# A change to a kernel

A Trainium2 kernel in raw Bass. Each change is traced through the code before it is run; then its result is given, and at the end why.

## The inputs

From the reference program:

~~~python
D_MODEL = 1024
BATCH = 1
SEQ = 256
DEPTH = 2
HEAD_DIM = 64
GROUP_W = D_MODEL // 4
MIX_W = 4 * GROUP_W
DIFF_HEADS = GROUP_W // HEAD_DIM
DIFF_QK_DIM = HEAD_DIM // 2
CONV_W = GROUP_W
CONV_KERNEL = 31
GMLP_HEADS = GROUP_W // HEAD_DIM
GMLP_W = GROUP_W
CHUNK = 128
FOX_HEADS = GROUP_W // HEAD_DIM
FOX_W = GROUP_W
D_FF = ((8 * D_MODEL // 3 + 127) // 128) * 128
Q_BLOCK = 128
N_MOD = 9
EPS = 1e-6
NEG_INF = -1e30
DIFF_Q0 = 0
DIFF_K0 = DIFF_Q0 + DIFF_HEADS * 2 * DIFF_QK_DIM
DIFF_V0 = DIFF_K0 + DIFF_HEADS * 2 * DIFF_QK_DIM
CONV0 = DIFF_V0 + DIFF_HEADS * HEAD_DIM
GMLP0 = CONV0 + 2 * CONV_W
FOX_Q0 = GMLP0 + 2 * GMLP_W
FOX_K0 = FOX_Q0 + FOX_W
FOX_V0 = FOX_K0 + FOX_W
FOX_F0 = FOX_V0 + FOX_W
IN_COLS = FOX_F0 + FOX_HEADS
HG_HEADS = 4
HG_DK = 128
HG_DV = 128
HG_WIDTH = HG_HEADS * HG_DK
HG_CHUNK = 64
AT_HEADS = 8
AT_KV_HEADS = 2
AT_HEAD_DIM = 64
AT_WIDTH = AT_HEADS * AT_HEAD_DIM
AT_KV_WIDTH = AT_KV_HEADS * AT_HEAD_DIM
WINDOW = 128
ATT_BLOCK = 128
def setup_inputs(seed=0):
    out = dict(first_inputs(seed))
    for name, value in second_inputs(seed + 1).items():
        if name != "x":
            out[name + "_2"] = value
    return out
def setup_inputs(seed=0):
    import zlib
    import numpy as np
    out = dict(_drawn_inputs(seed))
    spreads = {}
    factors = {'diff_qk_g': 5.321,
     'diff_out_g': 3.071,
     'conv_b': 4.621,
     'conv_norm_g': 3.65,
     'conv_norm_b': 8.0,
     'gmlp_norm_g': 7.01,
     'gmlp_norm_b': 8.0,
     'fox_qk_g': 8.0}
    for name, (base, spread) in spreads.items():
        noise = np.random.default_rng([zlib.crc32(name.encode()), seed]).standard_normal(out[name].shape)
        drawn = base * np.exp(spread * noise) if base else spread * noise
        out[name] = __import__('jax').numpy.asarray(drawn.astype(out[name].dtype))
    for name, factor in factors.items():
        out[name] = (out[name] * factor).astype(out[name].dtype)
    return out
~~~

## The kernel

This version passes the check below. Parts that the changes do not touch are left out, as marked.

~~~python
from contextlib import ExitStack
import concourse.bass as bass
from concourse import mybir
ALU = mybir.AluOpType
ACT = mybir.ActivationFunctionType
AX = mybir.AxisListType
F32 = mybir.dt.float32
F32R = mybir.dt.float32r
BF16 = mybir.dt.bfloat16
I32 = mybir.dt.int32
U8 = mybir.dt.uint8
P = 128
EPS = 1e-6
NEG = -1e30
GELU_A = 0.044715
GELU_B = -2.0 * 0.7978845608028654
LAM_INIT = (0.8 - 0.6, 0.8 - 0.6 * 0.7408182206817179)
MAGIC = 1597463007.0
# ... lines 19 to 24 stand in the diff
    def __call__(self, ins):
        ins.then_inc(self.sem, 1)
        self.k += 1
        self.eng.wait_ge(self.sem, self.k)
def program(nc, x, c, ada_w, ada_b, norm_g, ffn1_w_in, ffn1_w_out, ffn2_w_in, ffn2_w_out, w_in, w_out,
            diff_qk_g, diff_lambda, diff_out_g, conv_w, conv_b, conv_norm_g, conv_norm_b, gmlp_norm_g,
            gmlp_norm_b, gmlp_ws, gmlp_bs, fox_qk_g, fox_fb, norm_gains_2, w_ffn1_gate_2, w_ffn1_up_2,
            w_ffn1_down_2, w_in_2, hgrn_lower_bounds_2, hgrn_head_gain_2, attn_sinks_2, w_branch_hgrn_2,
            w_branch_attn_2, w_out_2, w_ffn2_gate_2, w_ffn2_up_2, w_ffn2_down_2, out):
    LAYERS, D, NADA = ada_w.shape
    S = x.shape[1]
    KC = D // P
    DFF = ffn1_w_out.shape[1]
    GROUPS = DFF // 256
    UNIT = 2048
    LOADED = 64
    CONVK = conv_w.shape[1]
    FFN_UNITS = 3 * GROUPS
    UNITS = {("ffn", 0): FFN_UNITS, ("ffn", 1): FFN_UNITS, ("mix", 0): 15, ("mix", 1): 27}
    NU = [sum(UNITS[(p, b)] for p in PARTS) for b in range(2)]
    assert all(n % 3 == 0 for n in NU) and S == 256 and D == 1024 and LAYERS == 2
    with ExitStack() as ctx:
# ... lines 47 to 58 left out
        gain = sb("gain", [P, D])
# ... lines 60 to 63 left out
        rstat = sb("rstat", [P, 2, 4])
# ... lines 65 to 102 left out
        xs = u8[:, :].rearrange("p (a d) -> p a d", a=2)
        hid32 = u8[:, 0:512].rearrange("p (a f) -> p a f", a=2)
        prod = sq8[:, 0:512].rearrange("p (a f) -> p a f", a=2)
        rtmp = sq8[:, 0:1024].rearrange("p (f d) -> p f d", f=2)
        junk = sq8[:, 1024:2048].rearrange("p (f d) -> p f d", f=2)
        sig = sq8[:, 1536:2048].rearrange("p (a f) -> p a f", a=2)
# ... lines 109 to 161 left out
        ps = ctx.enter_context(nc.psum_tensor("ps", [P, 8, 512], F32))
        ACC, PVB, XT, HT, MB = 2, 5, 6, 6, 7
        def sem(name):
            return ctx.enter_context(nc.semaphore(name))
        raw_loaded = [sem(f"raw_loaded{i}") for i in range(3)]
        hi_done, lo_done, unit_used = sem("hi_done"), sem("lo_done"), sem("unit_used")
        x_loaded, c_loaded, out_stored = sem("x_loaded"), sem("c_loaded"), sem("out_stored")
        stage_loaded, smalls_loaded = sem("stage_loaded"), sem("smalls_loaded")
        ada0_loaded = [sem(f"ada0_loaded{i}") for i in range(3)]
        ada0_used = sem("ada0_used")
        adag_loaded, adag_used = sem("adag_loaded"), sem("adag_used")
        adam_loaded = [sem(f"adam_loaded{i}") for i in range(2)]
        adam_used = sem("adam_used")
        acc_zeroed, acc_init, accg_init = sem("acc_zeroed"), sem("acc_init"), sem("accg_init")
        mod_summed, mod_read = sem("mod_summed"), sem("mod_read")
        gate0_summed, gate0_read = sem("gate0_summed"), sem("gate0_read")
        gain_loaded, gate_loaded = sem("gain_loaded"), sem("gate_loaded")
        consts_ready, consts2_ready, dconsts_ready = sem("consts_ready"), sem("consts2_ready"), sem("dconsts_ready")
        ones_ready, bias_loaded = sem("ones_ready"), sem("bias_loaded")
        setup_turned, setup_kept = sem("setup_turned"), sem("setup_kept")
        dve_step, pe_step, act_step, pool_step = sem("dve_step"), sem("pe_step"), sem("act_step"), sem("pool_step")
        sp_waited, pool_waited, dve_waited = sem("sp_waited"), sem("pool_waited"), sem("dve_waited")
# ... lines 184 to 190 stand in the diff
        tail_turned, tail_hidh, tail_hid = sem("tail_turned"), sem("tail_hidh"), sem("tail_hid")
        diag_ready, diag_used = sem("diag_ready"), sem("diag_used")
        ms_ready, y_ready = sem("ms_ready"), sem("y_ready")
        z_copied = [sem("z_copied0"), sem("z_copied1")]
        mix_names = ("convsig", "conv_in", "conv_done", "foxqk_sq", "foxqk_r", "foxqk", "diffqk_sq", "diffqk",
                     "fx", "fl", "foxcum", "scores", "scores_read", "nmax", "probs", "pnorm", "pturned", "pt",
                     "pv", "outh", "o", "gu_sq", "gu_t", "gu_e", "gu", "lnv", "lny", "gv", "gmix", "dout_sq",
                     "gmixed", "cmean", "cvar_sq", "cexp", "cy", "dout", "craw",
                     "sq", "lam", "sigm", "silu", "hz", "hz1", "hz2", "hz3", "hz4", "ld", "le", "lx", "lmm", "sunk", "esink",
                     "hpv", "hsq", "gates", "branch", "mixed", "mixh", "hcum", "taken", "hgs", "hfin", "att_read")
        s = {n: sem(n) for n in mix_names}
        def cols8(w, l, at, n=256):
            return w.rearrange("l (c p) n -> l p c n", p=P)[l, :, :, at:at + n]
        def half4(w, l, half, at):
            v = w.rearrange("l (h c p) n -> (l h) p c n", c=4, p=P)
            return v[2 * l + half:2 * l + half + 1, :, :, bass.ds(at, 256)].rearrange("l p c n -> p (l c) n")
        def rows2(w, l, g, n):
            v = w.rearrange("l (g f p) n -> (l g) p f n", f=2, p=P)
            return v[bass.ds(l * n + g, 1)].rearrange("l p f n -> p (l f) n")
# ... lines 210 to 290 left out
        def _(sp):
# ... lines 292 to 298 left out
            def load(L, k, pieces, i=0):
                sp.wait_ge(lo_done, L.unit(k, i) + 1)
                sp.sem_inc(sp_waited, 1)
# ... lines 302 to 312 left out
            for L in layers():
                for kind, j, k0 in parts(L.b):
                    n, l = L.sub(j), L.l
                    m = n + 1 if n < 5 else 0
                    if kind == "ffn":
# ... lines 318 to 328 left out
                        def tile_of(two, odd, t):
                            q = 3 * odd + t
                            sp.wait_ge(adam_used, 24 * (m - 1) + 6 * two + (q + 1))
                            sp.sem_inc(sp_waited, 1)
# ... lines 333 to 336 left out
                        def group(i, two=None, odd=0):
                            tiles = m and two is not None
                            gu(k0 + 2, 0, i * 256 + 256, i)
                            if n == 0 and two is None and i == 0:
# ... lines 341 to 349 left out
                            if n == 0 and two is not None:
                                sp.wait_ge(adag_used, 2 * two + (odd + 1))
                                sp.sem_inc(sp_waited, 1)
# ... lines 353 to 367 left out
                    def tiles(i):
                        for q in (2 * i - 6, 2 * i - 5):
                            if 0 <= q < 24:
                                sp.wait_ge(adam_used, 24 * (m - 1) + q + 1)
                                sp.sem_inc(sp_waited, 1)
# ... lines 373 to 404 left out
            for a in range(2):
                sp.wait_ge(h_ready, 4 * (SUBS - 1) + 2 * a + 2)
# ... lines 407 to 442 left out
        def _(pe):
# ... lines 444 to 485 left out
            def turn_x(n, a, f):
                pe.wait_ge(xs_ready, 4 * n + 2 * a + f + 1)
                if a:
                    pe.wait_ge(x_ready, 4 * n + f + 1)
                for q in range(4):
                    ins = pe.matmul(ps[:, XT + f, q * P:q * P + P],
                                    xs[:, a, 512 * f + q * P:512 * f + q * P + P], ident[:, :], is_transpose=True,
                                    start=(q == 0), stop=True, skip_group_check=True)
                ins.then_inc(xt_done, 1)
            def rest_x(n, a, f):
                pe.wait_ge(xh_ready, 4 * n + 2 * a + f + 1)
                pe.matmul(ps[:, XT + f, :], minus[:, :], xh[:, 4 * f:4 * f + 4, a * P:a * P + P], start=False, stop=True,
                          skip_group_check=True).then_inc(rest_done, 1)
            def ffn(L, n, j, k0):
                g0, h0, m = L.ffn(j) * GROUPS, L.ffn(j) * (GROUPS - 1), (n + 1 if n < 5 else 0)
                def gate_up(k, a, half):
                    wh, wl = as4(whi, k % 3), as4(wlo, k % 3)
                    t = slice(a * P, a * P + P)
# ... lines 504 to 508 left out
                def gate_up_first(k, a, half, part):
                    wh, wl = as4(whi, k % 3), as4(wlo, k % 3)
                    t = slice(a * P, a * P + P)
# ... lines 512 to 522 left out
                def turn_last(a):
                    pe.wait_ge(h32_ready, 2 * (g0 + GROUPS - 1) + a + 1)
                    for f in range(2):
                        ins = pe.transpose(ps[:, HT + a, f * P:f * P + P],
                                           hid32[:, a, f * P:f * P + P], ident[:, :])
                    ins.then_inc(tail_turned, 1)
                def turn_hid(g):
                    pe.wait_ge(h32_ready, 2 * (g0 + g) + 2)
                    for f in range(2):
                        for a in range(2):
                            ins = pe.transpose(ps[:, HT, f * S + a * P:f * S + a * P + P],
                                               hid32[:, a, f * P:f * P + P], ident[:, :])
                    ins.then_inc(ht_done, 1)
                def down(k, a, fs=(0, 1), last=False):
                    wh, wl = as2(whi, k % 3), as2(wlo, k % 3)
                    t = slice(a * P, a * P + P)
# ... lines 539 to 541 left out
                            ah, al = lasth[:, 2 * a + f, :], lastl[:, 2 * a + f, :]
                        for b in range(2):
                            ins = tok3(ps[:, ACC + 2 * a + b, :], ah, al,
                                       wh[:, f, 512 * b:512 * b + 512], wl[:, f, 512 * b:512 * b + 512],
                                       skip_group_check=True)
                    return ins
                def zero_sums():
                    for b in range(4):
                        pe.matmul(ps[:, ACC + b, :], zerow[:, :], zerow[:, 0:1].to_broadcast([P, 512]), start=True,
                                  stop=True, skip_group_check=True)
                if n == 0:
                    pe.wait_ge(consts_ready, 1)
                    pe.wait_ge(minus_ready, 1)
                turn_x(n, 0, 0)
                split_ready(L, k0)
                gate_up_first(k0, 0, 0, 0)
                turn_x(n, 0, 1)
                gate_up_first(k0, 0, 0, 1)
                split_ready(L, k0 + 1)
                gate_up_first(k0 + 1, 0, 1, 0)
                gate_up_first(k0 + 1, 0, 1, 1).then_inc(gu_ready, 1)
                turn_x(n, 1, 0)
                if n:
                    zero_sums()
                gate_up_first(k0, 1, 0, 0)
                turn_x(n, 1, 1)
                gate_up_first(k0, 1, 0, 1).then_inc(unit_used, 1)
                if n == 0:
                    turn_setup()
                gate_up_first(k0 + 1, 1, 1, 0)
                gate_up_first(k0 + 1, 1, 1, 1).then_inc(unit_used, 1)
                if n == 0:
                    pe.wait_ge(setup_kept, 1)
                    zero_sums()
                def group(i, k, g, sums=None, last=False):
                    if not isinstance(i, int):
                        k, g = k0, i
                    ki = 0 if isinstance(i, int) else i
                    between = sums or (lambda q: None)
                    split_ready(L, k + 2, ki)
                    pe.wait_ge(h32_ready, 2 * (g0 + g) + 1)
                    gate_up(k + 2, 0, 0)
                    between(0)
                    pe.wait_ge(h32_ready, 2 * (g0 + g) + 2)
                    gate_up(k + 2, 1, 0).then_inc(unit_used, 1)
                    between(1)
                    turn_hid(g)
                    split_ready(L, k + 3, ki)
# ... lines 590 to 621 left out
            def scores(L, st, q, k, base, width, gates=False):
# ... lines 623 to 629 left out
                for r0 in sorted({base(h)[0] for h in range(4)}):
                    if last is not None:
# ... lines 632 to 713 left out
            def mix1(L, n, j, k0):
# ... lines 715 to 754 left out
                def branch(q, order):
                    wh, wl = as4(whi, (at + q) % 3), as4(wlo, (at + q) % 3)
                    split_ready(L, at + q)
                    for r, kcs in order:
                        for kc in kcs:
                            if q >= 2:
                                ah, al = xh[:, kc, :], xl[:, kc, :]
                            elif kc < 2:
# ... lines 763 to 770 left out
                def project(u, a):
# ... lines 772 to 775 left out
                    t = slice(a * P, a * P + P)
# ... lines 777 to 831 left out
            def mix0(L, n, j, k0):
# ... lines 833 to 857 left out
                def project(e, a):
# ... lines 859 to 861 left out
                    t = slice(a * P, a * P + P)
# ... lines 863 to 934 left out
        def _(act):
# ... lines 936 to 939 left out
            act.activation(condT[:, 1, :], condT[:, 0, :], ACT.Sigmoid).then_inc(act_setup, 1)
# ... lines 941 to 943 left out
                    act.activation(prm[:, t * P:t * P + n], ps[:, 3, t * P:t * P + n], ACT.Copy)
                act.activation(wsT[:, :, :].rearrange("p h t -> p (h t)"),
                               ps[:, 4:6, :].rearrange("p b n -> p (b n)"), ACT.Copy).then_inc(setup_kept, 1)
            def setup_exps():
                act.wait_ge(s["lam"], 1)
                act.activation(lamb[:, 4:8], lamb[:, 0:4], ACT.Exp)
                act.activation(lbt[:, 2:4, :], lbt[:, 0:2, :], ACT.Exp).then_inc(act_setup, 1)
            def setup_log():
                act.wait_ge(s["lam"], 2)
                act.activation(lbt[:, 5, :], lbt[:, 4, :], ACT.Ln).then_inc(act_setup, 1)
            def hi(L, k, i=0):
                act.wait_ge(raw_loaded[k % 3], LOADED * L.turn(k, i) + LOADED)
                act.wait_ge(unit_used, L.unit(k, i) + 1)
                if L.b == 0 and unit_form(L, k) == "F":
                    act.activation(as8(whi, k % 3)[:, :, 0:4], as8(raw, k % 3)[:, :, 0:4],
                                   ACT.Copy).then_inc(hi_done, 1)
                else:
                    act.activation(whi[:, k % 3, :], raw[:, k % 3, :], ACT.Copy).then_inc(hi_done, 1)
            def used(L, k, i=0):
# ... lines 963 to 968 stand in the diff
                if f == 0:
                    acc_ready(act, n, a)
                if a:
                    act.wait_ge(ysq_ready, 4 * (n - 6) + f + 1)
                    if n < SUBS - 1:
                        act.wait_ge(sq_ready, 4 * (n + 1) + f + 1)
                act.activation(junk[:, f, :], ps[:, ACC + 2 * a + f, :], ACT.Square, scale=scale,
                               accum_out=psq[:, 2 * a + f:2 * a + f + 1]).then_inc(ysq_ready, 1)
            def upper_x(n, a, f):
                act.wait_ge(xt_done, 4 * n + 2 * a + f + 1)
                act.activation(xh[:, 4 * f:4 * f + 4, a * P:a * P + P],
                               ps[:, XT + f, :].rearrange("p (c t) -> p c t", c=4), ACT.Copy).then_inc(xh_ready, 1)
            def lower_x(n, a, f):
                act.wait_ge(rest_done, 4 * n + 2 * a + f + 1)
                act.activation(xl[:, 4 * f:4 * f + 4, a * P:a * P + P],
                               ps[:, XT + f, :].rearrange("p (c t) -> p c t", c=4), ACT.Copy).then_inc(x_ready, 1)
            def boundary(n, L, k0):
                post = n - 1 if n > 6 else None
                scale = 1.0 / 32 if (n - 1) % 3 == 1 else 1.0 / 16
                if post is not None:
                    post_square(post, 0, 0, scale)
                    post_square(post, 0, 1, scale)
                if n == SUBS:
# ... lines 992 to 997 stand in the diff
                    post_square(post, 1, 0, scale)
                    post_square(post, 1, 1, scale)
                hi(L, k0 + 1)
                upper_x(n, 0, 0)
                if PARTS[n % 3] == "mix":
                    upper_x(n, 0, 1)
                    lower_x(n, 0, 0)
# ... lines 1005 to 1022 stand in the diff
                    upper_x(n, 1, 1)
                    lower_x(n, 1, 0)
                else:
                    lower_x(n, 1, 0)
                    upper_x(n, 1, 1)
                lower_x(n, 1, 1)
            def first():
                act.wait_ge(x_loaded, 16)
                for a in range(2):
                    for f in range(2):
                        if a:
                            act.wait_ge(sq_ready, f + 1)
                        act.activation(junk[:, f, :], h[:, a, 512 * f:512 * f + 512], ACT.Square, scale=1.0 / 32,
                                       accum_out=ssq[:, 2 * a + f:2 * a + f + 1]).then_inc(sq_ready, 1)
                L = layers()[0]
                hi(L, 0)
                for q in range(2):
                    act.wait_ge(mod_summed, q + 3)
                    act.activation(shift[:, 512 * q:512 * q + 512], ps[:, q, :], ACT.Copy).then_inc(mod_read, 1)
                upper_x(0, 0, 0)
                hi(L, 1)
                lower_x(0, 0, 0)
                upper_x(0, 0, 1)
                lower_x(0, 0, 1)
                for f in range(2):
                    upper_x(0, 1, f)
                    lower_x(0, 1, f)
                setup_kept_out()
            def summed(m, q):
                act.wait_ge(mod_summed, SUMS[m] + q + 1)
                if q < 2:
                    act.activation(shift[:, 512 * q:512 * q + 512], ps[:, sumb(m), :], ACT.Copy).then_inc(mod_read, 1)
                else:
                    act.activation(gate[:, m % 2, 512 * (q - 4):512 * (q - 4) + 512], ps[:, sumb(m), :], ACT.Copy,
                                   scale=1.0 if m % 3 == 1 else 0.5).then_inc(mod_read, 1)
            def gate0(q):
                act.wait_ge(gate0_summed, q + 1)
                act.activation(gate[:, 0, 512 * q:512 * q + 512], ps[:, MB, :], ACT.Copy,
                               scale=0.5).then_inc(gate0_read, 1)
            def ffn(L, n, j, k0):
                g0, h0, m = L.ffn(j) * GROUPS, L.ffn(j) * (GROUPS - 1), (n + 1 if n < 5 else 0)
                def sigmoid(g, a, k=0, i=0):
                    if a:
# ... lines 1066 to 1072 stand in the diff
                                   ACT.Copy).then_inc(hidh_ready, 1)
                def upper_last(a):
                    act.wait_ge(tail_turned, 2 * L.ffn(j) + a + 1)
                    act.activation(lasth[:, 2 * a:2 * a + 2, :],
                                   ps[:, HT + a, 0:S].rearrange("p (c t) -> p c t", c=2),
                                   ACT.Copy).then_inc(tail_hidh, 1)
                if n == 0:
                    hi(L, k0 + 2)
                sigmoid(0, 0)
                sigmoid(0, 1, k0 + 1)
                hi(L, k0 + 3)
                with act.Fori(0, GROUPS - 3) as i:
                    hi(L, k0 + 4, i)
                    upper(i)
                    hi(L, k0 + 5, i)
                    sigmoid(i + 1, 0)
                    sigmoid(i + 1, 1, k0 + 3, i)
                    hi(L, k0 + 6, i)
                g = GROUPS - 3
# ... lines 1092 to 1117 left out
                if n < SUBS - 1:
                    hi(L, k + 9)
                upper_last(1)
            def rs(st, e, y, ms):
                act.wait_ge(ms_ready, e + 1)
                st(act.activation(y, ms, ACT.Ln, bias=epsc[:, 0:1]))
                act.activation(y, y, ACT.Exp, scale=-0.5).then_inc(y_ready, 1)
# ... lines 1125 to 1143 left out
            def mix1(L, n, j, k0):
# ... lines 1145 to 1149 left out
                def decay(n):
# ... lines 1151 to 1153 left out
                    act.activation(e[:, :, 0:b], e[:, :, 0:b], ACT.Exp, scale=-1.0)
# ... lines 1155 to 1173 left out
                st(act.activation(u8h[0], u8h[0], ACT.Exp, scale=-1.0))
# ... lines 1175 to 1184 left out
                st(act.activation(sq8h[0], sq8h[0], ACT.Exp, scale=-1.0))
# ... lines 1186 to 1188 left out
                act.activation(sq8h[1], HQ[:, :, :].rearrange("p h t -> p (h t)"), ACT.Sigmoid).then_inc(s["sigm"], 1)
# ... lines 1190 to 1224 left out
                act.activation(u8h[0], HG[:, :, :].rearrange("p h t -> p (h t)"), ACT.Sigmoid).then_inc(s["sigm"], 1)
                copied(L, 14)
                gb = GA[:, 8:16, :].rearrange("p c t -> p (c t)")
                act.activation(gb, gb, ACT.Sigmoid).then_inc(s["gates"], 1)
# ... lines 1229 to 1246 left out
                act.activation(ga, ga, ACT.Sigmoid).then_inc(s["gates"], 1)
# ... lines 1248 to 1257 left out
            def mix0(L, n, j, k0):
# ... lines 1259 to 1271 left out
                act.activation(zt["cg"], zt["cg"], ACT.Sigmoid, scale=-GELU_B).then_inc(s["gu_e"], 1)
# ... lines 1273 to 1277 left out
                st(act.activation(w, w, ACT.Exp, scale=-1.0))
# ... lines 1279 to 1291 left out
                copy(7, ACT.Sigmoid)
# ... lines 1293 to 1310 left out
                act.activation(zt["dq"], zt["dq"], ACT.Sigmoid, scale=-GELU_B).then_inc(s["gu_e"], 1)
# ... lines 1312 to 1327 left out
                act.activation(zt["cg"], zt["ca"], ACT.Square, scale=2.0).then_inc(s["sq"], 1)
# ... lines 1329 to 1335 left out
                act.activation(zt["cg"], zt["ca"], ACT.Sigmoid).then_inc(s["cexp"], 1)
# ... lines 1337 to 1348 left out
            boundary(SUBS, None, 0)
        @block.vector
        def _(dve):
            tt, ts, stt = dve.tensor_tensor, dve.tensor_scalar, dve.scalar_tensor_tensor
# ... lines 1353 to 1369 left out
            def root(w, low, high, eps):
                m, y, t = w[:, 0:1], w[:, 1:2], w[:, 2:3]
                st(stt(m, low, eps, high, ALU.add, ALU.add))
                ts(y.bitcast(I32), m.bitcast(I32), -0.5, MAGIC, ALU.mult, ALU.add)
                st(ts(w[:, 3:4], m, -0.5, None, ALU.mult))
                for _ in range(3):
                    st(stt(t, y, y, w[:, 3:4], ALU.mult, ALU.mult))
                    st(stt(y, t, 1.5, y, ALU.add, ALU.mult))
                return y
            dve.wait_ge(consts_ready, 1)
            ts(minus[:, :], ident[:, :], -1.0, None, ALU.mult).then_inc(minus_ready, 1)
            def ada_first(ks):
                for k in ks:
# ... lines 1383 to 1387 left out
                    for c in [slice(0, 2048)] if k < KC - 1 else [slice(512 * q, 512 * q + 512) for q in (2, 3, 0, 1)]:
                        stt(acc[:, c], adaf[:, k % 3, c], condT[:, 2, k:k + 1], acc[:, c], ALU.mult,
                            ALU.add).then_inc(ada0_used, 1)
            def first_root(a):
                dve.wait_ge(sq_ready, 2 * a + 2)
                root(rstat[:, a, :], ssq[:, 2 * a:2 * a + 1], ssq[:, 2 * a + 1:2 * a + 2], EPS)
# ... lines 1394 to 1428 left out
            def level_masks(part):
# ... lines 1430 to 1438 left out
                for n in ((1,), (2, 3, 4), (5, 6, 7))[part]:
                    b = 1 << (n - 1)
                    st(ts(ge, xf, float(b), None, ALU.is_ge))
                    st(stt(hmask[:, n, :], xf, float(2 * b), ge, ALU.is_lt, ALU.mult))
            def lo(L, k, i=0):
                dve.wait_ge(hi_done, L.unit(k, i) + 1)
                if L.b == 0 and unit_form(L, k) == "F":
                    a = [as8(t, k % 3)[:, :, 0:4] for t in (wlo, raw, whi)]
                else:
                    a = [t[:, k % 3, :] for t in (wlo, raw, whi)]
                tt(a[0], a[1], a[2].bitcast(F32), ALU.subtract).then_inc(lo_done, 1)
            def used(L, k, i=0):
                dve.wait_ge(unit_used, L.unit(k, i) + 4)
            def newton(st, e, ms, y, t, r):
                dve.wait_ge(y_ready, e + 1)
                st(tt(t, y, y, ALU.mult))
                st(stt(t, ms, EPS, t, ALU.add, ALU.mult))
                st(ts(t, t, -0.5, 1.5, ALU.mult, ALU.add))
                st(tt(r, y, t, ALU.mult))
            def residual(n, a, f):
                if f == 0:
                    acc_ready(dve, n, a)
                o = ps[:, accb(n, a) + f, :]
                d = h[:, a, 512 * f:512 * f + 512]
                st(tt(rtmp[:, f, :], o, gate[:, n % 2, 512 * f:512 * f + 512], ALU.mult))
                tt(d, d, rtmp[:, f, :], ALU.add).then_inc(h_ready, 1)
            def post_scaled(n, a, f):
                dve.wait_ge(ysq_ready, 4 * (n - 6) + 2 * a + f + 1)
                if a:
                    dve.wait_ge(h_ready, 4 * n + f + 1)
                st(tt(rtmp[:, f, :], ps[:, ACC + 2 * a + f, :], gate[:, n % 2, 512 * f:512 * f + 512], ALU.mult))
            def post_root(n, a):
                return root(pstat[:, a, :], psq[:, 2 * a:2 * a + 1], psq[:, 2 * a + 1:2 * a + 2],
                            EPS if n % 3 == 1 else 4 * EPS)
            def post_residual(n, a, f, y):
                d = h[:, a, 512 * f:512 * f + 512]
                stt(d, rtmp[:, f, :], y, d, ALU.mult, ALU.add).then_inc(h_ready, 1)
            def finish(n, a):
                if n < 6:
                    residual(n, a, 0)
                    residual(n, a, 1)
                else:
                    post_scaled(n, a, 0)
                    post_scaled(n, a, 1)
                    y = post_root(n, a)
                    post_residual(n, a, 0, y)
                    post_residual(n, a, 1, y)
            def norm_root(n, a):
                dve.wait_ge(sq_ready, 4 * n + 2 * a + 2)
                root(rstat[:, a, :], ssq[:, 2 * a:2 * a + 1], ssq[:, 2 * a + 1:2 * a + 2], EPS)
            def gained(n, a, f):
                c = slice(512 * f, 512 * f + 512)
                return tt(xs[:, a, c], h[:, a, c], gain[:, c], ALU.mult)
            def scale_x(n, a, f):
                o = xs[:, a, 512 * f:512 * f + 512]
                c = slice(512 * f, 512 * f + 512)
                r = rstat[:, a, 1:2]
                if n < 6:
                    if f:
                        st(gained(n, a, f))
                    stt(o, o, r, shift[:, c], ALU.mult, ALU.add).then_inc(xs_ready, 1)
# ... lines 1500 to 1506 stand in the diff
                    return
                if n < 6:
                    dve.wait_ge(mod_read, SUMS[n] + 6)
                    gained(n, 0, 0)
                else:
                    dve.wait_ge(gate_loaded, 16 * (n - 5))
                norm_root(n, 0)
                scale_x(n, 0, 0)
                scale_x(n, 0, 1)
                lo(L, k0 + 1)
                finish(n - 1, 1)
                if n < 6:
                    gained(n, 1, 0)
                norm_root(n, 1)
                scale_x(n, 1, 0)
                scale_x(n, 1, 1)
            def summed(m, q):
                dve.wait_ge(mod_summed, SUMS[m] + q + 1 if m else q - 1)
                if q == 2:
                    dve.wait_ge(gain_loaded, 16 * (m + 1))
                c = slice(512 * (q - 2), 512 * (q - 2) + 512)
                stt(gain[:, c], ps[:, sumb(m) if m else q, :], 1.0, gain[:, c], ALU.add, ALU.mult).then_inc(mod_read, 1)
            def first():
# ... lines 1530 to 1533 left out
                st(gained(0, 0, 0))
                scale_x(0, 0, 0)
                lo(L, 0)
                scale_x(0, 0, 1)
                lo(L, 1)
                st(gained(0, 1, 0))
                scale_x(0, 1, 0)
                scale_x(0, 1, 1)
            def ada(m, q, two=0):
                at, k = q % 2, 2 * two + q // 3
                dve.wait_ge(adam_loaded[at], (16 * (12 * (m - 1) + q // 2 + 1)) + 48 * two)
                if q == 0:
                    dve.wait_ge(acc_init, 16 * m)
                dve.wait_ge(adam_used, 24 * (m - 1) + 6 * two + (q + 2))
                seg = acc[:, 1024 * (q % 3):1024 * (q % 3) + 1024]
                scalar = condT[:, 2, bass.ds(k, 1)]
                stt(seg, adam[:, at, :], scalar, seg, ALU.mult, ALU.add).then_inc(adam_used, 1)
            def ada_gate(k):
                dve.wait_ge(adag_loaded, 16 * k + 16)
                dve.wait_ge(accg_init, 16)
                dve.wait_ge(adag_used, k + 1)
                stt(accg, adag, condT[:, 2, bass.ds(k, 1)], accg, ALU.mult, ALU.add).then_inc(adag_used, 1)
# ... lines 1556 to 1565 stand in the diff
                       hidh[:, :, :].bitcast(F32).rearrange("p f t -> p (f t)"), ALU.subtract).then_inc(hid_ready, 1)
                def lower_last(a):
                    dve.wait_ge(tail_hidh, 2 * L.ffn(j) + a + 1)
                    c = slice(2 * a, 2 * a + 2)
                    tt(lastl[:, c, :], ps[:, HT + a, 0:S].rearrange("p (c t) -> p c t", c=2),
# ... lines 1571 to 1576 stand in the diff
                    tiles = m and two is not None
                    lo(L, k0 + 4, i)
                    if tiles:
                        ada(m, 3 * odd, two)
                    lower(i)
                    lo(L, k0 + 5, i)
                    product(i + 1, 0)
                    if tiles:
                        ada(m, 3 * odd + 1, two)
                    product(i + 1, 1)
                    if tiles:
                        ada(m, 3 * odd + 2, two)
                    lo(L, k0 + 6, i)
                    if n == 0 and two is not None:
                        ada_gate(2 * two + odd)
                if m:
                    with dve.Fori(0, KC // 2) as two:
                        group(2 * two, two, 0)
                        group(2 * two + 1, two, 1)
# ... lines 1596 to 1628 left out
                if n < SUBS - 1:
# ... lines 1630 to 1635 left out
            def logits(L, st, a, tile, mask, scale, g=None):
                dve.wait_ge(s["scores"], seq(L, ROUNDS, a + 1))
                stt(tile[:, :, 0:P], sc0, scale, mask[:, 0:P].unsqueeze(1).to_broadcast([P, 4, P]), ALU.mult, ALU.add)
                stt(tile[:, :, P:3 * P], sc1, scale, mask[:, P:3 * P].unsqueeze(1).to_broadcast([P, 4, 2 * P]),
                    ALU.mult, ALU.add).then_inc(s["scores_read"], 1)
                dve.wait_ge(s["scores_read"], seq(L, ROUNDS, a + 1))
                if g is not None:
                    for h in range(4):
                        ins = stt(tile[:, h, :], dist[:, :], -(2.0 ** -(4 * g + h + 1)), tile[:, h, :], ALU.mult, ALU.add)
# ... lines 1645 to 1647 left out
                if g is not None:
# ... lines 1649 to 1653 left out
            def sums_of(L, st, a, g=None):
                dve.wait_ge(s["probs"], seq(L, ROUNDS, a + 1))
                if g is not None:
# ... lines 1657 to 1666 left out
            def take(L, n):
# ... lines 1668 to 1671 left out
                else:
                    dve.sem_inc(dve_waited, 1)
                    dve.copy_predicated(AT[:, 0:8, :], hmask[:, n:n + 1, :].to_broadcast([P, 8, P]),
                                        stat2.rearrange("p (a t) -> p a t", a=8)).then_inc(s["taken"], 1)
            def mix1(L, n, j, k0):
# ... lines 1677 to 1716 left out
                def mixed(half):
                    c = 4 - 4 * half
                    for p in range(2):
                        dve.wait_ge(s["mixh"], 4 * l + 2 * half + p + 1)
                        o = slice(c + 2 * p, c + 2 * p + 2)
# ... lines 1722 to 1731 left out
                st(stt(u8h[1], hf, 0.0, u8h[0], ALU.min, ALU.subtract))
                tt(u8h[0], u8h[1], hf, ALU.subtract).then_inc(s["hz1"], 1)
                dve.wait_ge(s["hz1"], l + 1)
                for h in range(4):
                    seg = slice(h * S, h * S + S)
# ... lines 1737 to 1744 left out
                for b in range(8):
                    seg = slice((b % 2) * P, (b % 2) * P + P)
                    dve.tensor_tensor_scan(HC[:, b // 2, seg], ones_row[:, :], HF[:, b // 2, seg], 0.0, ALU.mult, ALU.add)
                dve.wait_ge(s["hz2"], l + 1)
                dve.sem_inc(dve_waited, 1)
# ... lines 1750 to 1806 left out
                st(stt(hf, hf, prm[:, HGN + l:HGN + l + 1], root_r, ALU.mult, ALU.mult))
# ... lines 1808 to 1823 left out
            def mix0(L, n, j, k0):
# ... lines 1825 to 1833 left out
                def head_norm(e, y, gains, names, done):
                    newton(st, L.event(e), stat2, y, u8h[1], u8h[0])
                    for i, name in enumerate(names):
                        ins = stt(zt[name], zt[name], gains[:, 2 * l + i:2 * l + i + 1], u8[:, 512 * i:512 * i + 512],
# ... lines 1838 to 1852 left out
                dve.sem_inc(dve_waited, 1)
# ... lines 1854 to 1860 left out
                for _ in range(3):
                    st(tt(tmp, y, y, ALU.mult))
                    st(tt(tmp, tmp, half, ALU.mult))
                    st(stt(y, tmp, 1.5, y, ALU.add, ALU.mult))
# ... lines 1865 to 1876 left out
                st(stt(f, f, 0.0, w, ALU.min, ALU.subtract))
# ... lines 1878 to 1929 left out
                stt(s0f[:, 1024:1536], ps[:, 7, :], dog[:, l:l + 1], s0f[:, 512:1024], ALU.mult,
# ... lines 1931 to 1941 left out
                stt(ca2, mean, -4.0, ca2, ALU.mult, ALU.add).then_inc(s["craw"], 1)
# ... lines 1943 to 1963 left out
            boundary(SUBS, None, 0)
        @block.gpsimd
        def _(pool):
            st = Steps(pool, pool_step)
            def until(sem_, value):
                pool.wait_ge(sem_, value)
                pool.sem_inc(pool_waited, 1)
            pool.dma_start(gain[:, :], norm_g[0, 0:1].rearrange("o d -> (o d)").partition_broadcast(P)
                           ).then_inc(gain_loaded, 16)
# ... lines 1973 to 1991 left out
            def next_gain(n):
                until(xs_ready, 4 * n + 4)
# ... lines 1994 to 1996 left out
                pool.dma_start(gain[:, :], src.rearrange("o d -> (o d)").partition_broadcast(P)
                               ).then_inc(gain_loaded, 16)
                if b:
                    pool.dma_start(gate[:, m % 2, :],
                                   norm_gains_2[l, 2 * j + 1:2 * j + 2].rearrange("o d -> (o d)").partition_broadcast(P)
                                   ).then_inc(gate_loaded, 16)
            def diagonals(l):
                for d in range(TAPS):
                    ch, tap = divmod(d, CONVK)
                    if d >= RING:
                        pool.wait_ge(diag_used, TAPS * l + d - (RING - 1))
                    w = prm[:, CW + 62 * l + 2 * tap + ch:CW + 1 + 62 * l + 2 * tap + ch]
                    pool.tensor_scalar(diag[d % RING], ident[:, :], w, 0.0, ALU.mult, ALU.add).then_inc(diag_ready, 1)
            def late_consts():
                st(pool.memset(wmask[:, :], 0.0))
                for at in (0, 2 * P):
                    st(pool.affine_select(out=wmask[:, at:at + P], in_=wmask[:, at:at + P], compare_op=ALU.is_ge,
                                          fill=NEG, base=0, pattern=[[-1, P]], channel_multiplier=1))
                st(pool.affine_select(out=wmask[:, P:2 * P], in_=wmask[:, P:2 * P], compare_op=ALU.is_gt, fill=NEG,
                                      base=0, pattern=[[1, P]], channel_multiplier=-1))
                st(pool.iota(iot2[:, 0:P], pattern=[[-1, P]], base=0, channel_multiplier=1))
                st(pool.iota(iot2[:, P:3 * P], pattern=[[-1, 2 * P]], base=P, channel_multiplier=1))
                st(pool.tensor_copy(dist[:, :], iot2[:, 0:3 * P]))
# ... lines 2020 to 2028 stand in the diff
                if n == 5:
                    late_consts()
_INS = ["x", "c", "ada_w", "ada_b", "norm_g", "ffn1_w_in", "ffn1_w_out", "ffn2_w_in", "ffn2_w_out", "w_in", "w_out",
        "diff_qk_g", "diff_lambda", "diff_out_g", "conv_w", "conv_b", "conv_norm_g", "conv_norm_b", "gmlp_norm_g",
        "gmlp_norm_b", "gmlp_ws", "gmlp_bs", "fox_qk_g", "fox_fb", "norm_gains_2", "w_ffn1_gate_2", "w_ffn1_up_2",
        "w_ffn1_down_2", "w_in_2", "hgrn_lower_bounds_2", "hgrn_head_gain_2", "attn_sinks_2", "w_branch_hgrn_2",
        "w_branch_attn_2", "w_out_2", "w_ffn2_gate_2", "w_ffn2_up_2", "w_ffn2_down_2"]
def kernel(**inputs):
    import numpy as _np
    import concourse.bacc as _bacc
    from concourse import mybir as _mybir
    from concourse.bass_utils import run_bass_kernel_spmd as _run
    nc = _bacc.Bacc("TRN2", target_bir_lowering=False, num_devices=1)
    arrays, args = {}, []
    for name in _INS:
        a = _np.ascontiguousarray(inputs[name])
        arrays[f"in_{name}_dram"] = a
        args.append(nc.dram_tensor(f"in_{name}_dram", a.shape, _mybir.dt.from_np(a.dtype), kind="ExternalInput").ap())
# ... lines 2047 to 2051 left out
~~~

## The check

Each version is built for the chip and then run in the instruction-level simulator with its race detector on. The run must end, and the outputs must be finite and agree with the reference within bounds. A version can fail by a data race, a semaphore race, a deadlock, NaN or inf, wrong values, a read of memory that it has not written, or a refusal by the build. The simulator fills memory that was never written with NaN and refuses most reads of bytes that still belong to an earlier tile.

## Change 1, to the kernel above

~~~diff
--- before.py
+++ after.py
@@ -19,6 +19,7 @@
 PARTS = ("ffn", "mix", "ffn")
 SUBS = 12
 EVENTS = (4, 1)
+LAZY = (6, 8, 9, 11)
 class Steps:
     def __init__(self, eng, sem):
         self.eng, self.sem, self.k = eng, sem, 0
@@ -184,7 +185,7 @@
         act_setup = sem("act_setup")
         acc_done, h_ready, sq_ready, ysq_ready = sem("acc_done"), sem("h_ready"), sem("sq_ready"), sem("ysq_ready")
         xs_ready, xt_done, xh_ready, x_ready = sem("xs_ready"), sem("xt_done"), sem("xh_ready"), sem("x_ready")
-        rest_done, minus_ready = sem("rest_done"), sem("minus_ready")
+        rest_done, minus_ready, r_ready = sem("rest_done"), sem("minus_ready"), sem("r_ready")
         gu_ready, sig_ready = sem("gu_ready"), sem("sig_ready")
         prod_ready, h32_ready = sem("prod_ready"), sem("h32_ready")
         ht_done, hidh_ready, hid_ready = sem("ht_done"), sem("hidh_ready"), sem("hid_ready")
@@ -963,6 +964,8 @@
                 act.wait_ge(unit_used, L.unit(k, i) + 4)
             def square(n, a, f):
                 act.wait_ge(h_ready, 4 * (n - 1) + 2 * a + f + 1)
+                if a and n in LAZY:
+                    act.wait_ge(sq_ready, 4 * n + f + 1)
                 act.activation(junk[:, f, :], h[:, a, 512 * f:512 * f + 512], ACT.Square, scale=1.0 / 32,
                                accum_out=ssq[:, 2 * a + f:2 * a + f + 1]).then_inc(sq_ready, 1)
             def post_square(n, a, f, scale):
@@ -992,6 +995,29 @@
                     post_square(post, 1, 0, scale)
                     post_square(post, 1, 1, scale)
                     return
+                if n in LAZY:
+                    if post is None:
+                        square(n, 0, 0)
+                    hi(L, k0 + 1)
+                    if post is not None:
+                        square(n, 0, 0)
+                    upper_x(n, 0, 0)
+                    if post is not None:
+                        post_square(post, 1, 0, scale)
+                    lower_x(n, 0, 0)
+                    square(n, 0, 1)
+                    if post is not None:
+                        post_square(post, 1, 1, scale)
+                    upper_x(n, 0, 1)
+                    lower_x(n, 0, 1)
+                    hi(L, k0 + 2)
+                    upper_x(n, 1, 0)
+                    square(n, 1, 0)
+                    lower_x(n, 1, 0)
+                    square(n, 1, 1)
+                    upper_x(n, 1, 1)
+                    lower_x(n, 1, 1)
+                    return
                 square(n, 0, 0)
                 square(n, 0, 1)
                 if post is not None:
@@ -1005,18 +1031,12 @@
                     lower_x(n, 0, 1)
                     square(n, 1, 0)
                     square(n, 1, 1)
-                elif post is None:
+                else:
                     lower_x(n, 0, 0)
                     square(n, 1, 0)
                     upper_x(n, 0, 1)
                     square(n, 1, 1)
                     lower_x(n, 0, 1)
-                else:
-                    lower_x(n, 0, 0)
-                    upper_x(n, 0, 1)
-                    square(n, 1, 0)
-                    lower_x(n, 0, 1)
-                    square(n, 1, 1)
                 hi(L, k0 + 2)
                 upper_x(n, 1, 0)
                 if PARTS[n % 3] == "mix":
@@ -1066,7 +1086,13 @@
                         act.wait_ge(unit_used, L.unit(k, i) + 4)
                     else:
                         act.wait_ge(gu_ready, g0 + g + 1)
-                    act.activation(sig[:, a, :], ps[:, a, 0:256], ACT.Sigmoid).then_inc(sig_ready, 1)
+                    if n not in LAZY:
+                        act.activation(sig[:, a, :], ps[:, a, 0:256], ACT.Sigmoid).then_inc(sig_ready, 1)
+                        return
+                    if isinstance(g, int) and g == 0:
+                        act.wait_ge(r_ready, 2 * LAZY.index(n) + a + 1)
+                    act.activation(sig[:, a, :], ps[:, a, 0:256], ACT.Sigmoid,
+                                   scale=rstat[:, a, 1:2]).then_inc(sig_ready, 1)
                 def upper(g):
                     act.wait_ge(ht_done, h0 + g + 1)
                     act.activation(hidh[:, :, :].rearrange("p f t -> p (f t)"), ps[:, HT, :],
@@ -1500,7 +1526,32 @@
                 else:
                     dve.wait_ge(gain_loaded, 16 * (n + 1))
                     stt(o, h[:, a, c], r, gain[:, c], ALU.mult, ALU.mult).then_inc(xs_ready, 1)
+            def lazy_boundary(n, L, k0):
+                dve.wait_ge(gate_loaded, 16 * (n - 5))
+                dve.wait_ge(gain_loaded, 16 * (n + 1))
+                for a in range(2):
+                    if n > 6:
+                        post_scaled(n - 1, a, 0)
+                        post_scaled(n - 1, a, 1)
+                        y = post_root(n - 1, a)
+                    for f in range(2):
+                        if n > 6:
+                            post_residual(n - 1, a, f, y)
+                        else:
+                            residual(n - 1, a, f)
+                        if a == 0:
+                            dve.wait_ge(h_ready, 4 * (n - 1) + f + 1)
+                            gained(n, 0, f).then_inc(xs_ready, 1)
+                    if a == 0:
+                        lo(L, k0 + 1)
+                token_root(n, 0)
+            def token_root(n, a):
+                norm_root(n, a)
+                dve.sem_inc(r_ready, 1)
             def boundary(n, L, k0):
+                if n in LAZY:
+                    lazy_boundary(n, L, k0)
+                    return
                 finish(n - 1, 0)
                 if n == SUBS:
                     finish(n - 1, 1)
@@ -1556,10 +1607,19 @@
             def ffn(L, n, j, k0):
                 g0, h0, m = L.ffn(j) * GROUPS, L.ffn(j) * (GROUPS - 1), (n + 1 if n < 5 else 0)
                 def product(g, a):
+                    r = rstat[:, a, 1:2]
                     dve.wait_ge(sig_ready, 2 * (g0 + g) + (a + 1))
-                    tt(prod[:, a, :], ps[:, a, 0:256], sig[:, a, :], ALU.mult).then_inc(prod_ready, 1)
+                    if n in LAZY:
+                        ins = stt(prod[:, a, :], ps[:, a, 0:256], r, sig[:, a, :], ALU.mult, ALU.mult)
+                    else:
+                        ins = tt(prod[:, a, :], ps[:, a, 0:256], sig[:, a, :], ALU.mult)
+                    ins.then_inc(prod_ready, 1)
                     dve.wait_ge(prod_ready, 2 * (g0 + g) + (a + 1))
-                    tt(hid32[:, a, :], prod[:, a, :], ps[:, a, 256:512], ALU.mult).then_inc(h32_ready, 1)
+                    if n in LAZY:
+                        ins = stt(hid32[:, a, :], prod[:, a, :], r, ps[:, a, 256:512], ALU.mult, ALU.mult)
+                    else:
+                        ins = tt(hid32[:, a, :], prod[:, a, :], ps[:, a, 256:512], ALU.mult)
+                    ins.then_inc(h32_ready, 1)
                 def lower(g):
                     dve.wait_ge(hidh_ready, h0 + g + 1)
                     tt(hidl[:, :, :].rearrange("p f t -> p (f t)"), ps[:, HT, :],
@@ -1571,6 +1631,8 @@
                        lasth[:, c, :].bitcast(F32), ALU.subtract).then_inc(tail_hid, 1)
                 lo(L, k0 + 2)
                 product(0, 0)
+                if n in LAZY:
+                    token_root(n, 1)
                 product(0, 1)
                 lo(L, k0 + 3)
                 def group(i, two=None, odd=0):
@@ -2020,9 +2082,20 @@
                 st(pool.iota(iot2[:, 0:P], pattern=[[0, P]], base=0, channel_multiplier=1))
                 st(pool.iota(iot2[:, P:2 * P], pattern=[[1, P]], base=0, channel_multiplier=0))
                 pool.drain().then_inc(consts2_ready, 1)
-            for n in range(SUBS - 1):
+            def gained(n):
+                until(gain_loaded, 16 * (n + 1))
+                until(xs_ready, 4 * n + 2)
+                for f in range(2):
+                    until(h_ready, 4 * (n - 1) + 2 + f + 1)
+                    c = slice(512 * f, 512 * f + 512)
+                    pool.tensor_tensor(xs[:, 1, c], h[:, 1, c], gain[:, c], ALU.mult).then_inc(xs_ready, 1)
+            for n in range(SUBS):
                 if n < 5:
                     start_sums(n)
+                if n in LAZY:
+                    gained(n)
+                if n == SUBS - 1:
+                    break
                 next_gain(n)
                 if n in (1, 4):
                     diagonals(n // 3)
~~~

### Trace

1. The hunks, in order.
 - `LAZY = (6, 8, 9, 11)`: sub-blocks with PARTS[n % 3] == "ffn", since 6%3=0, 8%3=2, 9%3=0, 11%3=2. All have n >= 6, layer kind b = 1.
 - New semaphore `r_ready`.
 - ScalarE `square`: extra wait on `sq_ready` when a = 1.
 - ScalarE `boundary`: new LAZY order of hi, square, post_square, upper_x, lower_x; the old `elif post is None`/`else` pair is merged.
 - ScalarE `sigmoid`: scale `rstat[:, a, 1:2]`, wait on `r_ready`.
 - VectorE `lazy_boundary`, `token_root`; `product` takes r; `token_root(n, 1)` between the products.
 - GpSimd `gained(n)` writes `xs[:, 1, :]`; loop extended to SUBS with a break.

2. Arithmetic. Before, for n >= 6, `stt(o, h, r, gain)` gives xs = h·r·gain. After, xs = h·gain, and gate and up are each scaled by r per token. Sigmoid(scale·g), prod = g·r·sig, hid = prod·r·up. That equals silu(r·g)·(r·u). Tokens sit on partitions in `ps[:, a, 0:256]`, since t = slice(a*P, ...) is the stationary side, so a [P,1] scalar is right. Values agree.

3. Is `rstat[:, a, 1:2]` the root? `root(rstat[:, a, :], ...)` returns w[:, 1:2]. `square` uses scale 1/32, so accum is the mean of squares over 1024. Agreed.

4. Counts of `xs_ready`. Four per n: VectorE `gained(n,0,f)` two, then GpSimd two. PE `turn_x` waits 4n+2a+f+1. For a=0, f=0: 4n+1, from VectorE. GpSimd's `until(xs_ready, 4*n + 2)` makes its increments follow VectorE's two, so value 4n+3 comes only from GpSimd. Non-LAZY n increments all on VectorE: could VectorE's increment at n+1 precede? It follows h_ready of n, far later. No mixed meeting.

5. `xs` versus junk and others. `xs = u8[:, :]`; post_residual uses rtmp in sq8[0:1024], junk in sq8[1024:2048]. sig = sq8[1536:2048], which overlaps junk f=1; prod = sq8[0:512] overlaps rtmp; hid32 = u8[0:512] overlaps xs[:,0,0:512].
 VectorE product(0,0) writes prod over rtmp f=0, same engine; rtmp's last reader is post_residual(1,0), earlier, with its `h_ready` later awaited by token_root(n,1) only after product(0,0). Is the write after read on one engine in order? VectorE is in-order FIFO, and product waits on sig_ready, which rests on gu_ready, which rests on x_ready for a=0. The a=1 rtmp reads: does sig_ready imply h_ready 4n? sigmoid(0,0) comes after ScalarE's square(n,1,1), which waited h_ready 4(n-1)+4. Ordered.
 sig write by sigmoid(0,0): `sig[:,0,:]` is sq8[1536:1792], junk f=1, written by square(n,1,1) on ScalarE. Same-engine write-after-write: is there a wait between? ScalarE `hi`, upper_x and lower_x intervene; sigmoid waits on `r_ready` 1, which is VectorE token_root(n,0), reaching sq_ready 4n+2 only. In the passing code the last square(n,1,1) also precedes sigmoid, with xs_ready of a=1 implied through xt_done (norm_root waits sq_ready 4n+4). Now xs no longer depends on sq_ready. This is a candidate.

6. Is sq_ready 4n+4 seen before sigmoid(0,0)'s write of sig[:,0,:]? VectorE token_root(n,1), waiting 4n+4, comes after product(0,0), which waits on sigmoid(0,0). ScalarE itself between: upper_x(n,1,1) waits xt_done 4n+4, from PE, from GpSimd `gained`, which waits h_ready only. lower_x waits rest_done. Nothing waits sq_ready 4n+4. So junk write by square(n,1,1) and sig write are two ScalarE writes with no wait. Does the code treat same-engine writes as needing waits? The code adds `if a and n in LAZY: act.wait_ge(sq_ready, 4 * n + f + 1)` for exactly a junk write after junk write, and `first()` and post_square hold likewise. That indicates the detector's rule covers same-engine write-after-write. The Trainium skill states ScalarE queues are strict FIFO, yet advises same-engine waits for reads after writes. However the intervening instructions matter: hi before n=0 aside, sequence after square(n,1,1) is upper_x(n,1,1), lower_x(n,1,1), then sigmoid. ScalarE's upper_x(n,1,1) and later increments: PE's rest_x(n,1,1) waits xh_ready 4n+4, an increment made by upper_x(n,1,1) after square on the in-order queue; lower_x waits rest_done 4n+4. So ScalarE has waited for a chain from the completion of upper_x, issued after the square. If completions are in order on the FIFO engine, the square has completed.

7. Does the existing code rely on such in-order completion? In `first()`, the second-round junk write waits on sq_ready f+1 directly, with one other activation between. In `post_square` a=1 waits ysq_ready and sq_ready. In ffn, `sigmoid(0,1)` writes sig[:,1,:], also junk f=1. So this order rests on FIFO completion, which the Trainium skill supports for ScalarE dispatch but does not state for completion. The point stays open as a lesser suspicion.

8. ScalarE junk order for n = 9 (post = 8). post_square(8,1,0) waits sq_ready 4·9+1 = 37, made by square(9,0,0) earlier in the list; post_square(8,1,1) waits 38, made by square(9,0,1) earlier. square(9,1,0) overwrites junk f=0 after post_square(8,1,0): h_ready 4·8+3 = 35 comes after VectorE's post_scaled, which waited on that ysq_ready. Closed.

9. Deadlock walk for n = 9. VectorE: post_scaled(8,0,·) needs ysq 9, 10, made first by ScalarE; then h_ready 33, 34 and xs_ready 37, 38; lo(k0+1) needs hi(k0+1), ScalarE's next item. post_scaled(8,1,0) needs ysq 11, after upper_x(9,0,0), which needs turn_x from xs_ready 37. post_scaled(8,1,1) needs ysq 12, after lower_x(9,0,0), which PE's rest_x feeds. token_root(9,0) needs sq_ready 38, already made. GpSimd needs h_ready 35, 36. product(0,0) needs sigmoid(0,0), which needs r_ready 2·2+1 = 5; n = 6 and 8 gave 4. No cycle appears.

10. PSUM accumulators. PE runs `turn_x(n, 1, 0)` and then `if n: zero_sums()`, which writes banks ACC..ACC+3 = 2, 3, 4, 5. What frees these banks? turn_x(n,1,0) waits xs_ready 4n+3 and x_ready 4n+1. Formerly VectorE made xs_ready 4n+3 after all of `finish(n - 1, 1)`, so every accumulator read was over. Now GpSimd makes it after h_ready 4(n-1)+3 alone.
 For n = 9 that h_ready is post_residual(8,1,0), which follows post_scaled(8,1,0) and post_scaled(8,1,1); each is held by `st`, and each follows its post_square. All four banks are read. Closed for 8, 9 and 11 where n > 6.

11. For n = 6 the other branch runs: `residual(n - 1, a, f)`. With a = 1: residual(5,1,0) reads one bank, then increments h_ready to 4·5+3 = 23. Only afterwards does residual(5,1,1) issue `tt(rtmp[:, 1, :], ps[:, accb(5,1) + 1, :], ...)`. Sub-block 5 is an ffn whose `down` sums into `ps[:, ACC + 2 * a + b, :]`, so that bank is 2+2+1 = 5 (the body of `accb` is left out, but the sums of `down` lie there).
 GpSimd at 23 runs its first tensor_tensor and makes xs_ready 27 = 4·6+3. PE's turn_x(6,1,0) passes on 27 and on x_ready 25, and zero_sums writes bank 5. Does another wait close it? split_ready(k0+1) comes from lo(k0+1), which VectorE issues at the end of a = 0. x_ready comes from ScalarE items for a = 0; with post None they wait on h_ready 21 and 22 at most. h_ready 24 is awaited only by GpSimd's f = 1 pass, whose xs_ready 28 serves the later turn_x(6,1,1), and by square(6,1,1). Nothing orders VectorE's bank 5 read before PE's write.

12. GpSimd operands: xs, h and gain are SBUF, so no PSUM rule is met. xs[:,1,:] is u8[1024:2048], apart from hid32 at 0:512. next_gain waits xs_ready 4n+4, after GpSimd's own reads. At n = 11 the break comes after gained. Closed.

13. Weighing: counts, arithmetic and progress hold. The PE zeroing of bank 5 against VectorE's residual(5,1,1) at n = 6 is unordered on every schedule as a matter of waits, even if timing usually favours the read. The sig/junk order in step 7 is weaker. The forecast is a data race at the entry to sub-block 6.

Verdict before the run: it fails with a data race (chance of passing: 10 in 100).

### Result

The version failed with a data race.

~~~text
PsumBankConflict: PSUM bank conflict (core 0): PE WRITE(ps) and the earlier DVE READ(ps) both use PSUM bank 5, partitions 0-31, and nothing orders them: the earlier instruction is DVE instruction #964 and engine PE is only synchronized with DVE instructions through #963.
Prior Instruction I-13022 : DVE TensorTensor out=[dt.float32@sq8_set+512:[[2048, 128], [1, 512]]] in=[dt.float32@ps_set+2560:[[4096, 128], [1, 512]], dt.float32@gate_set+1536:[[2048, 128], [1, 512]]] op=AluOpType.mult  update:S[dve_step]++1
Current Instruction I-4929 :  PE Matmult out=[dt.float32@ps_set+2560:[[4096, 128], [1, 512]]] in=[dt.bfloat16@zerow_set:[[128, 128], [0, 512]], dt.bfloat16@zerow_set:[[128, 128], [1, 128]]] start_tensor_calc=True stop_tensor_calc=True tile_size=(128, 128) tile_position=(0, 0) 
~~~

## Trying a fix

Step 11 found this. PE's write is `zero_sums()` at n = 6; DVE #964, I-13022, is `residual(5, 1, 1)` reading bank 5 into `rtmp` at sq8+512. The synchronization through #963 is `h_ready` 23. PE needs 24, which is `4 * n`, before zeroing.

~~~diff
--- before.py
+++ after.py
@@ -564,4 +564,5 @@
                 turn_x(n, 1, 0)
                 if n:
+                    pe.wait_ge(h_ready, 4 * n)
                     zero_sums()
                 gate_up_first(k0, 1, 0, 0)
~~~

The fourth `h_ready` increment of sub-block n - 1 follows its last accumulator read, so all four banks are free at count 4n. VectorE reaches it without needing the zeroing or any later PE work, so no cycle is expected; later increments need PE's new sums. The same-engine order of `junk` and `sig` is carried by `upper_x(n, 1, 1)` through `rest_done`. Left-out lines could still hide a second fault. Chance of passing: 85 in 100.

The patched version passed the check.

The run confirms the cause and the wait on `h_ready` count 4n; the patched version was not run on a chip. The patch cures the fault: that count follows the last accumulator read. It orders more than needed at n = 8, 9 and 11, where both PSUM reads of a = 1 precede its first `h_ready`, and repeats a standing order at n = 2, 3 and 5. GpSimd keeps its products, and the check reports no other fault.

## Why change 1 failed

The Trainium skill's PSUM page gives the rule: two engines may not use one bank and quadrant at once. Before the change, VectorE itself made the `xs_ready` increment in `scale_x(6, 1, 0)`, after all of `finish(n - 1, 1)`, so PE's wait covered every accumulator read. A chip could be harmed: overlapping accesses raise a collision and spoil reads, and an early zeroing would lose the sum. Not run there.

The trace in hindsight. The forecast was right. Step 11 decided it, and its numbers recount. It inferred the bank from `down` because `accb` is left out; the address 2560 in the message confirms it.

Step 5 holds two false phrases. The first: "its `h_ready` later awaited by token_root(n,1)". `norm_root` waits on `sq_ready` 4n+4; `h_ready` is awaited by ScalarE's `square` before that. The step's conclusion is unaffected. The second: `hi` does not intervene between `square(n, 1, 1)` and `sigmoid(0, 0)`. In the LAZY order `hi(L, k0 + 2)` comes before `square(n, 1, 0)`, and only `upper_x(n, 1, 1)` and `lower_x(n, 1, 1)` stand between, as step 6 then lists. The words "only" in step 6 and "alone" in step 10, said of GpSimd's wait on `h_ready`, are also false: `gained` waits on `gain_loaded` and on `xs_ready` 4n+2 as well. Neither wait orders the accesses in question, so both conclusions stand.

The sig/junk doubt of steps 5 to 7 is untouched by the repair, and the patched version carries it; the check therefore accepts that ScalarE order. What a chip does there is not run.

To carry over. When a semaphore increment moves to another engine, list every access that the old engine's program order placed before it, and check each against what the new engine waits for. Do this for each branch: here the n > 6 branch finishes both PSUM reads before its first h_ready, while n = 6 interleaves them.
